# A change to a kernel

A Trainium2 kernel in raw Bass for eight cores. Each change is traced through the code before it is run; then its result is given, and at the end why.

## The inputs

From the reference program:

~~~python
D_MODEL = 2048
BATCH = 1
SEQ = 512
DEPTH = 1
CHUNK = 64
Q_BLOCK = 128
HEAD_DIM = 128
N_HEADS_TOTAL = D_MODEL // HEAD_DIM
N_MEM_HEADS = 4
N_FOX_HEADS = (N_HEADS_TOTAL - N_MEM_HEADS) // 2
N_GDN_HEADS = N_HEADS_TOTAL - N_MEM_HEADS - N_FOX_HEADS
FOX_W = N_FOX_HEADS * HEAD_DIM
GDN_W = N_GDN_HEADS * HEAD_DIM
MEM_W = N_MEM_HEADS * HEAD_DIM
MIX_W = FOX_W + GDN_W + MEM_W
MEM_LEN = 256
CONV_WIDTH = 4
FF_DIM = -(-8 * D_MODEL // (3 * 256)) * 256
NORM_EPS = 1e-6
_SIZES = (FOX_W, FOX_W, FOX_W, N_FOX_HEADS,
          3 * GDN_W, GDN_W, N_GDN_HEADS, N_GDN_HEADS,
          MEM_W)
IN_COLS = sum(_SIZES)
SPLITS = tuple(int(s) for s in np.cumsum(_SIZES)[:-1])
kernel_name = "hymba_fox_gdn_memory_layer"
_drawn_inputs = setup_inputs
def setup_inputs(seed: int = 0) -> dict:
    key = jax.random.key(seed)
    ks = jax.random.split(key, 24)
    nrm = lambda k, shape, s: jax.random.normal(k, shape, jnp.float32) * s
    gain = lambda k, shape: 1.0 + 0.02 * jax.random.normal(k, shape, jnp.float32)
    dt = jnp.exp(jax.random.uniform(ks[9], (DEPTH, N_GDN_HEADS), jnp.float32,
                                    minval=math.log(1e-3), maxval=math.log(1e-1)))
    return {
        "x": nrm(ks[0], (BATCH, SEQ, D_MODEL), 1.0),
        "mem": nrm(ks[1], (BATCH, MEM_LEN, D_MODEL), 1.0),
        "norm_mix": gain(ks[2], (DEPTH, D_MODEL)),
        "w_in": nrm(ks[3], (DEPTH, D_MODEL, IN_COLS), D_MODEL ** -0.5),
        "fox_f_bias": 2.0 + 0.1 * jax.random.normal(ks[4], (DEPTH, N_FOX_HEADS), jnp.float32),
        "fox_q_norm": gain(ks[5], (DEPTH, HEAD_DIM)),
        "fox_k_norm": gain(ks[6], (DEPTH, HEAD_DIM)),
        "gdn_conv": nrm(ks[7], (DEPTH, CONV_WIDTH, 3 * GDN_W), CONV_WIDTH ** -0.5),
        "gdn_a_log": jnp.log(jax.random.uniform(ks[8], (DEPTH, N_GDN_HEADS), jnp.float32, minval=1.0, maxval=16.0)),
        "gdn_dt_bias": dt + jnp.log(-jnp.expm1(-dt)),
        "gdn_out_norm": gain(ks[10], (DEPTH, HEAD_DIM)),
        "mem_norm": gain(ks[11], (DEPTH, D_MODEL)),
        "w_mem_kv": nrm(ks[12], (DEPTH, D_MODEL, 2 * MEM_W), D_MODEL ** -0.5),
        "mem_q_norm": gain(ks[13], (DEPTH, HEAD_DIM)),
        "mem_k_norm": gain(ks[14], (DEPTH, HEAD_DIM)),
        "w_out": nrm(ks[15], (DEPTH, MIX_W, D_MODEL), MIX_W ** -0.5),
        "norm_ffn": gain(ks[16], (DEPTH, D_MODEL)),
        "w_gate_up": nrm(ks[17], (DEPTH, D_MODEL, 2 * FF_DIM), D_MODEL ** -0.5),
        "w_down": nrm(ks[18], (DEPTH, FF_DIM, D_MODEL), FF_DIM ** -0.5),
    }
def setup_inputs(seed=0):
    import zlib
    import numpy as np
    out = dict(_drawn_inputs(seed))
    spreads = {}
    factors = {'norm_mix': 3.78,
     'fox_f_bias': 109.816,
     'fox_q_norm': 8.0,
     'fox_k_norm': 8.0,
     'gdn_out_norm': 6.664,
     'mem_norm': 8.0,
     'mem_q_norm': 8.0,
     'mem_k_norm': 8.0,
     'norm_ffn': 11.683}
    for name, (base, spread) in spreads.items():
        noise = np.random.default_rng([zlib.crc32(name.encode()), seed]).standard_normal(out[name].shape)
        drawn = base * np.exp(spread * noise) if base else spread * noise
        out[name] = __import__('jax').numpy.asarray(drawn.astype(out[name].dtype))
    for name, factor in factors.items():
        out[name] = (out[name] * factor).astype(out[name].dtype)
    return out
~~~

## The kernel

This version passes the check below. Parts that the changes do not touch are left out, as marked.

~~~python
from contextlib import ExitStack
from dataclasses import dataclass
import numpy as np
import concourse.bass as bass
from concourse import mybir
F32 = mybir.dt.float32
F32R = mybir.dt.float32r
ALU = mybir.AluOpType
ACT = mybir.ActivationFunctionType
AX = mybir.AxisListType
P = 128
N_CORES = 8
D_MODEL = 2048
SEQ = 512
OWN = SEQ // N_CORES
# ... lines 16 to 18 left out
CHUNK = 64
# ... lines 20 to 30 left out
NCH = SEQ // CHUNK
assert OWN == CHUNK
ROW_G = N_FOX
N_PAIRS = N_GDN // 2
# ... lines 35 to 40 left out
NG = N_FOX + 2 * N_GDN
# ... lines 42 to 53 left out
SLOT = 1024
SCRATCH = 256
UPG = KD // 2
VPG = 2 * UPG
OUT_UNIT0 = N_GROUPS * UPG
# ... lines 59 to 71 stand in the diff
N_CG = D_MODEL // 512
RAW = 4
RAW_BIG = 8
SPL = 3
# ... lines 76 to 89 left out
GU_END = [max(i for i, p in enumerate(FFN) if p[0] == "gu" and p[1] == c) for c in range(N_CHUNKS)]
# ... lines 91 to 97 left out
N_PROJ = sum(b[0] < OUT_UNIT0 for b in BLOCKS)
EARLY_PLACES = ["extra0", "extra1", "own0", "own1", "ring1", "spare", "own2"]
# ... lines 100 to 113 left out
BLOCK_OF = {u: i for i, b in enumerate(BLOCKS) for u in b}
CONST = {}
def const_array():
    t = np.arange(P)
    r, c = t[:, None] % CHUNK, np.arange(CHUNK)[None, :]
# ... lines 119 to 130 left out
    at = 0
# ... lines 132 to 144 left out
PAR = {}
# ... lines 146 to 152 left out
def build(nc, x, mem, w_proj, w_out, w_gate_up, w_down, const, gate_mats, par, mask, keep, carry, gate_rows, out):
    ctx = ExitStack()
    with ctx:
        at = [1024 + SCRATCH]
        def place(name, cols, dt=F32, offset=None):
            if offset is None:
                offset = at[0]
                at[0] += -(-4 * cols // 32) * 32
            return nc.alloc_sbuf_tensor_at(name, [P, cols], dt, offset=offset)
        x_at = at[0]
# ... lines 163 to 168 left out
        split_at = at[0]
# ... lines 170 to 172 left out
        assert at[0] - split_at == 4 * 3 * 2 * SLOT
        m_at = at[0]
# ... lines 175 to 187 left out
        res_at = at[0] - 4 * TT * D_MODEL
# ... lines 189 to 200 left out
        qs, q2, q_sq2, orn = (pair_of(part_of(2 * OWN)) for _ in range(4))
        a_sb, dqk = (part_of(OWN) for _ in range(2))
        o_sq = qs.rearrange("p a t -> p (a t)")
        work = place("work", 6 * SLOT)
# ... lines 205 to 212 stand in the diff
        lt = work[:, 5632:6144].rearrange("p (c j) -> p c j", c=NCH)
        cin_k, cin_v = res_t[:, 0:SEQ + HALO], res_t[:, SEQ + HALO:2 * (SEQ + HALO)]
        @dataclass
        class HeadTiles:
# ... lines 217 to 231 left out
        early_tiles = HeadTiles(cols_of(work, 2048, SEQ), cols_of(work, 2560, SEQ), cols_of(work, 4096, OWN + SEQ),
                                cols_of(work, 4672, OWN), cols_of(work, 3072, OWN + SEQ), cols_of(work, 5120, SEQ),
                                cols_of(work, 3648, TT * OWN), cols_of(work, 0, SEQ))
# ... lines 235 to 239 left out
        h_gain = work[:, 0:1024].rearrange("p (k t) -> p k t", k=KD)
        gu_tok, silu_gate = work[:, 1024:1536], work[:, 1536:1792].rearrange("p (f t) -> p f t", f=4)
        h_sq = [work[:, 1792 + 512 * i:2304 + 512 * i] for i in range(2)]
        fold = work[:, 2816:2944]
        keep_t = work[0:NG, 5120:5632]
        rows, carry_t = work[0:NG, 1024:1536], work[0:NG, 1536:2048]
        gate_m = work[:, 3072:4096].rearrange("p (i c) -> p i c", i=8)
        mem_in = work[:, 1024:1024 + MT * D_MODEL].rearrange("p (t c) -> p t c", t=MT)
# ... lines 248 to 251 left out
        gz = work[0:NG, 0:SEQ]
        gl = work[0:NG, SEQ:2 * SEQ]
        nc_row_t = place("nc_row", SEQ)
        nc_row = nc_row_t[0:OWN]
        gb_row = place("gb_row", SEQ)[:, :].rearrange("p (c j) -> p c j", c=NCH)
# ... lines 257 to 260 left out
        K = {n: cst[:, a:b] for n, (a, b) in CONST.items()}
# ... lines 262 to 265 left out
        A = {n: prm[:, a:b] for n, (a, b) in PAR.items()}
        gate_w = A["gate_w"].rearrange("p (k c) -> p k c", k=KD)
        conv_w = A["conv"].rearrange("p (s h j) -> p s h j", s=3, h=N_GDN)
# ... lines 269 to 275 left out
        coef = small(1)
# ... lines 277 to 282 left out
        kdf = small(nc8).rearrange("p (h c) -> p h c", h=N_PAIRS)
# ... lines 284 to 298 left out
        q_root = small(1 + N_MEM)
        comb = small(2)
        assert at[0] <= 224 * 1024, at[0]
        psum = ctx.enter_context(nc.psum_tensor("psum", [P, 8 * 512], F32))
# ... lines 303 to 309 stand in the diff
        two = lambda t, i: t[:, 2 * SLOT * i:2 * SLOT * i + 2 * SLOT]
        places = {f"big{i}": two(big_raw, i // 2 + RAW_BIG // 2 * (i % 2)) for i in range(RAW_BIG)}
        places |= {"spare": two(res_t, 3), "own2": two(own_raw, 0)}
        for i in range(2):
# ... lines 314 to 317 left out
        def sem(name):
            if name not in sems:
                sems[name] = ctx.enter_context(nc.semaphore(name))
            return sems[name]
# ... lines 322 to 350 left out
        def head_visit(t):
            out_ = []
            for n, (kind, h) in enumerate(GROUPS):
# ... lines 354 to 356 left out
                if 0 <= v < (GDN_VISITS if kind == "gdn" else 16):
                    out_.append((n, kind, h, v))
            return out_
# ... lines 360 to 368 stand in the diff
            return 10 if n < N_GROUPS - 1 else 9
        def turn_visit(n):
            return 13 if n < N_GROUPS - 1 else 11
# ... lines 372 to 382 left out
        def own_ready_for(eng, what, h):
            eng.wait_ge(sem("own_ready"), 1 + max(i for i, (w, h0) in enumerate(OWN_COLS) if w == what and h0 <= h))
        def bcl(ap, n):
            return ap.unsqueeze(2).to_broadcast([ap.shape[0], ap.shape[1], n])
        block = ctx.enter_context(nc.Block())
        @block.sync
        def _(sp):
# ... lines 390 to 415 left out
            first, early = N_PROJ + len(EARLY_PLACES), N_PROJ - 8
            for b in [*range(early), *range(N_PROJ, first), *range(early, N_PROJ), *range(first, len(BLOCKS))]:
# ... lines 418 to 426 left out
        def _(pe):
            mm = nc.tensor.matmul
# ... lines 429 to 486 left out
            def own_mms(u, g, k, a):
                hi, lo = w_tiles(u, a, a + OWN_W)
                dst = bank[0][:, 0:OWN_W]
                if OWN_COLS[g][0] == "gq":
                    ts_ = slice(SEQ - P, SEQ)
                    mm(dst, x_hi[:, k, ts_], hi, start=(k == 0), stop=False)
                    mm(dst, x_hi[:, k, ts_], lo, start=False, stop=False)
                    return mm(dst, x_lo[:, k, ts_], hi, start=False, stop=(k == KD - 1))
# ... lines 495 to 497 left out
            def own_turn(i):
                pe.wait_ge(sem("own_copied"), i + 1)
                pe.wait_ge(sem("const_in"), 16)
                for j in range(2):
                    if OWN_COLS[i][0] == "gq":
                        dst, fold = bank[0][:, j * P:j * P + OWN + HALO], K["ident"][:, P - OWN - HALO:P]
                    else:
                        dst, fold = bank[0][:, j * OWN:j * OWN + OWN], K["ident64"]
                    last = mm(dst, own_tok[:, j * HD:j * HD + HD], fold, start=True, stop=True)
# ... lines 507 to 536 left out
                last.then_inc(unit_done, 1)
            def banks_free(n):
                if n == 0:
                    pe.wait_ge(sem("gate_exps"), 1)
# ... lines 541 to 548 stand in the diff
                tl = tiles_of(n)
                pe.wait_ge(sem("sq_ready"), refined(n) + 1)
                if kind == "fox":
                    mm(T[0][:, OWN0:SEQ], K["ones"], tl.q_sq, start=True, stop=True)
                else:
                    mm(T[0][0:OWN, 0:1], tl.q_sq, K["ones"][:, 0:1], start=True, stop=True)
                nk = MEM_LEN if kind == "mem" else SEQ
                mm(T[1][:, 0:nk], ones_r[:, :], k_sq_hi[:, 0:nk], start=True, stop=False)
                mm(T[1][:, 0:nk], ones_r[:, :], k_sq_lo[:, 0:nk], start=False, stop=True) \
                    .then_inc(sem("ssq_ready"), 1)
            def mem_side(n, h, v):
# ... lines 560 to 563 left out
                if v == 7:
                    for t in range(MT):
                        last = nc.tensor.transpose(T[2][:, t * P:t * P + P], tl.v_all[:, t * P:t * P + P], K["ident"])
                    last.then_inc(sem("tok_ready"), 1)
                if v == 8:
# ... lines 569 to 571 left out
                    mm(T[0][0:OWN, 0:MEM_LEN], mq[:, h, :], tl.k_all[:, 0:MEM_LEN], start=True, stop=True) \
                        .then_inc(sem("mem_scores"), 1)
                if v == turn_visit(n):
                    pe.wait_ge(sem("mem_probs"), h + 1)
                    for i in range(MT):
                        last = nc.tensor.transpose(T[1][:, i * OWN:i * OWN + OWN], tl.pr[:, i * P:i * P + P],
                                                   K["ident"][0:OWN, 0:OWN])
                    last.then_inc(sem("mem_turned_p"), 1)
                if v == turn_visit(n) + 1:
                    pe.wait_ge(sem("mem_pt"), h + 1)
                    pe.wait_ge(sem("vtok_ready"), refined(n) + 1)
                    for i in range(MT):
                        last = mm(T[2][:, 0:OWN], tl.vtok[:, i, :], tl.pt[:, i * OWN:i * OWN + OWN], start=(i == 0),
                                  stop=(i == MT - 1))
                    last.then_inc(sem("mem_pv"), 1)
            def fox_side(n, h, v):
# ... lines 588 to 591 left out
                if v == 7:
                    for t in range(TT):
                        last = nc.tensor.transpose(T[2][:, t * P:t * P + P], tl.v_all[:, t * P:t * P + P], K["ident"])
                    last.then_inc(sem("tok_ready"), 1)
                if v == 8:
                    pe.wait_ge(sem("qn_ready"), refined(n) + 1)
                    pe.wait_ge(sem("kn_ready"), refined(n) + 1)
                    mm(T[0][0:OWN, :], tl.qn, tl.k_all, start=True, stop=True).then_inc(sem("fox_scores"), 1)
# ... lines 600 to 605 left out
                if v == turn_visit(n) + 1:
                    pe.wait_ge(sem("fox_pt"), h + 1)
                    pe.wait_ge(sem("vtok_ready"), refined(n) + 1)
                    for i in range(TT):
                        last = mm(T[2][:, 0:OWN], tl.vtok[:, i, :], tl.pt[:, i * OWN:i * OWN + OWN], start=(i == 0),
                                  stop=(i == TT - 1))
                    last.then_inc(sem("fox_pv"), 1)
            def gdn_side(n, h, v):
# ... lines 614 to 616 left out
                rows = [slice(64 * a, 64 * a + 64) for a in range(2)]
                if v == 3:
# ... lines 619 to 621 left out
                    for c in range(NCH):
                        for a in range(2):
                            last = mm(T[2][rows[a], 64 * c:64 * c + 64], k2[:, c, a], k2[:, c, a], start=True, stop=True)
                    last.then_inc(sem("gram_ready"), 1)
                    for c in range(NCH):
                        nc.tensor.transpose(T[c // 4][:, c % 4 * P:c % 4 * P + P],
                                                   k2[:, c].rearrange("p a t -> p (a t)"), K["ident"])
                if v == 5:
# ... lines 630 to 632 left out
                    for c in range(NCH):
                        last = nc.tensor.transpose(bank[3 + 4 * (c // 4)][:, c % 4 * P:c % 4 * P + P],
                                                   v2[:, c].rearrange("p a t -> p (a t)"), K["ident"])
                    last.then_inc(sem("v_turned"), 1)
                l, second = level(v)
                if 1 <= l <= 5 and not second:
# ... lines 639 to 641 left out
                    else:
                        pe.wait_ge(sem("inv_updated"), 5 * p + l - 1)
                    for c in range(NCH):
                        for s in rows:
                            last = mm(y_ps[s, 64 * c:64 * c + 64], coup[s, (l - 1) % 2, c], inv[s, 0, c], start=True, stop=True)
                    last.then_inc(sem("y_ready"), 1)
                    if l == 1:
                        pe.wait_ge(sem("v_scaled"), p + 1)
                        for a in range(2):
                            last = mm(at_ps[rows[a], :], k2[:, NCH - 1, a], q2[:, a], start=True, stop=True)
                        last.then_inc(sem("at_ready"), 1)
                if 1 <= l <= 5 and second:
                    pe.wait_ge(sem("y_copied"), 5 * p + l)
                    if l == 1:
                        pe.wait_ge(sem("at_scaled"), p + 1)
                    for c in range(NCH):
                        for s in rows:
# ... lines 659 to 679 stand in the diff
                    pe.wait_ge(sem("b_copied"), NCH * p + NCH - c)
                    if c == NCH - 1:
                        pe.wait_ge(sem("k_scaled"), p + 1)
                    if c > 0:
                        for a, s in enumerate(rows):
                            last = mm(q_ps[a], kbg[s, c], b_sb[s, c], start=True, stop=True)
                        last.then_inc(sem("q_ready"), 1)
                    else:
                        for i in range(NCH):
# ... lines 689 to 695 stand in the diff
            def out_unit(j):
                u, (i, hf) = OUT_UNIT0 + j, OUT[j]
                kind, h = MIX[i]
                pe.wait_ge(sem(kind + "_mixed"), h // 2 + 1 if kind == "gdn" else h + 1)
# ... lines 700 to 733 left out
            for hf in range(2):
                pe.wait_ge(sem("h_added"), hf + 1)
                for b in range(4):
                    last = nc.tensor.transpose(bank[4 + hf][:, P * b:P * b + P], resid[hf][:, P * b:P * b + P], K["ident"])
                last.then_inc(sem("h_turned"), 1)
            def h_sum():
                pe.wait_ge(sem("part_sq"), 2)
                pe.wait_ge(sem("fold_made"), 1)
                mm(bank[7][:, 0:1], fold, ss2[:, 0:1], start=True, stop=False)
                mm(bank[7][:, 0:1], fold, ss2[:, 1:2], start=False, stop=True).then_inc(sem("ss2_sum"), 1)
# ... lines 744 to 768 left out
        def _(act):
# ... lines 770 to 775 left out
            def hi_half(u):
# ... lines 777 to 783 left out
                fn(w_hi[:, s:s + unit_cols(u)], raw_unit(u), ACT.Copy).then_inc(hi_done, 1)
# ... lines 785 to 807 left out
            def x_split(k):
                act.wait_ge(sem("x_turned"), k + 1)
                fn(x_hi[:, k, :], x_bank(k), ACT.Copy, scale=A["norm_mix"][:, k:k + 1]).then_inc(sem("x_hi_done"), 1)
            def mem_split(j):
                act.wait_ge(sem("mem_turned"), j + 1)
                for k in (2 * j, 2 * j + 1):
                    fn(um_hi[:, k, :], mem_bank(j)[:, (k % 2) * 256:(k % 2) * 256 + 256], ACT.Copy,
                       scale=A["mem_norm"][:, k:k + 1]).then_inc(sem("mem_hi_done"), 1)
            def take_k(n, kind, h):
# ... lines 817 to 820 left out
                fn(dst, bank[1][:, 0:w], ACT.Copy).then_inc(sem("bank1_taken"), 1)
            def own_copy(g):
# ... lines 823 to 825 left out
                fn(own_tok, bank[0][:, 0:OWN_W], ACT.Copy).then_inc(sem("own_copied"), 1)
            def own_take(i):
# ... lines 828 to 836 left out
                fn(dst, src, ACT.Silu if what == "z" else ACT.Copy).then_inc(sem("own_ready"), 1)
                if what == "z":
                    roots_table()
            def squares(n, kind, h):
# ... lines 841 to 851 left out
                fn(k_sq_hi[:, 0:nk], tl.k_sq[:, 0:nk], ACT.Copy).then_inc(sem("sq_hi_done"), 1)
            def factors(n, kind):
# ... lines 854 to 860 left out
                inv_root(q_root[0:OWN, n:n + 1], T[0][0:OWN, 0:1], 1.0 / HD).then_inc(sem("rn_ready"), 1)
            def mem_side(n, h, v):
# ... lines 863 to 867 left out
                if v == exp_visit(n):
                    act.wait_ge(sem("mem_max"), h + 1)
                    fn(tl.pr[:, 0:MEM_LEN], T[0][0:OWN, 0:MEM_LEN], ACT.Exp, scale=q_root[0:OWN, n:n + 1], bias=nmx,
                       accum_out=rsum).then_inc(sem("mem_exp"), 1)
                if v == turn_visit(n):
                    act.wait_ge(sem("mem_turned_p"), h + 1)
                    fn(tl.pt[:, 0:MT * OWN], T[1][:, 0:MT * OWN], ACT.Copy).then_inc(sem("mem_pt"), 1)
            def fox_side(n, h, v):
# ... lines 876 to 886 left out
                if v == exp_visit(n):
                    act.wait_ge(sem("fox_max"), h + 1)
                    fn(tl.pr, tl.pr, ACT.Exp, bias=nmx, accum_out=rsum).then_inc(sem("fox_exp"), 1)
                if v == turn_visit(n):
                    act.wait_ge(sem("fox_turned_p"), h + 1)
                    fn(tl.pt, T[1][:, 0:TT * OWN], ACT.Copy).then_inc(sem("fox_pt"), 1)
            def gdn_side(n, h, v):
                p, a = divmod(h, 2)
                if v == 0 and a == 0:
# ... lines 896 to 899 left out
                    for i in range(2):
                        act.dma_start(gb_row[64 * i:64 * i + 64].rearrange("p c j -> p (c j)"),
# ... lines 902 to 904 left out
                if v == 2:
                    act.wait_ge(sem("conv_step"), 3 * TAPS * h + 2 * TAPS)
                    fn(q2[:, a], q2[:, a], ACT.Silu)
                    fn(k2[:, :, a], k2[:, :, a], ACT.Silu).then_inc(sem("k_silu"), 1)
# ... lines 909 to 914 left out
                if v == 5:
                    act.wait_ge(sem("ss_ready"), p + 1)
                    fn(k_ln, k_ss, ACT.Ln, bias=eps).then_inc(sem("k_ln"), 1)
                    act.wait_ge(sem("f_args"), p + 1)
                    fn(f_exp, f_arg, ACT.Exp)
# ... lines 920 to 926 stand in the diff
                    act.wait_ge(sem("k_silu"), h + 1)
                    fn(q_sq2, q2, ACT.Square, scale=HD * EPS ** 0.5)
                l, second = level(v)
# ... lines 930 to 955 stand in the diff
                fn(gl, gl, ACT.Ln, bias=K["ones"][0:NG, 0:1]).then_inc(sem("gate_ln"), 1)
            def gate_factors():
                act.wait_ge(sem("gate_sums"), 1)
                act.dma_start(mask_t, mask).then_inc(sem("mask_in"), 16)
                act.wait_ge(sem("gate_sums_read"), 1)
                fn(egl, bank[5][:, 6 * n4:8 * n4].rearrange("p (j t h) -> p j t h", j=2, t=TT), ACT.Exp)
                fn(kdf, g_suffix, ACT.Exp).then_inc(sem("gate_exps"), 1)
            for k in range(4):
                x_split(k)
            for t in range(OUT_VISIT0 + N_OUT_VISITS):
# ... lines 966 to 975 left out
                if t == 4:
                    act.wait_ge(sem("wg_clear"), 1)
                    fn(wg[:, :, 0:NG], gate_w, ACT.Copy).then_inc(sem("gate_w_hi"), 1)
# ... lines 979 to 986 left out
                if t == VPG:
                    act.wait_ge(sem("gates_ready"), 1)
                    fn(gz, bank[3][WG_LO:WG_LO + NG, :], ACT.Copy).then_inc(sem("gates_low"), 1)
# ... lines 990 to 995 left out
                if t == VPG + 3:
                    act.wait_ge(sem("rows_summed"), 1)
                    act.dma_start(gate_rows[0:NG, :], rows).then_inc(sem("rows_stored"), 16)
# ... lines 999 to 1019 left out
            for c in range(N_CHUNKS):
# ... lines 1021 to 1023 left out
                fn(gu_tok, bank[c % 2], ACT.Copy, scale=r2).then_inc(sem("gu_copied"), 1)
# ... lines 1025 to 1030 left out
        def _(dve):
            tt, ts, stt, copy = (nc.vector.tensor_tensor, nc.vector.tensor_scalar, nc.vector.scalar_tensor_tensor,
# ... lines 1033 to 1038 left out
            def lo_half(u):
# ... lines 1040 to 1043 left out
                tt(w_lo[:, s], raw_unit(u), w_hi[:, s].bitcast(F32), ALU.subtract).then_inc(lo_done, 1)
# ... lines 1045 to 1054 left out
            def take_v(n, kind, h):
# ... lines 1056 to 1063 left out
                copy(dst, bank[2][:, 0:w]).then_inc(sem("bank2_taken"), 1)
# ... lines 1065 to 1079 left out
            def scale_probs(kind, n, h, w):
# ... lines 1081 to 1083 left out
                ts(pr[:, 0:w], pr[:, 0:w], rrec, None, ALU.mult).then_inc(sem(kind + "_probs"), 1)
            def mem_side(n, h, v):
# ... lines 1086 to 1090 left out
                if v == 7:
                    dve.wait_ge(sem("tok_ready"), refined(n) + 1)
                    copy(tl.vtok[:, 0:MT, :].rearrange("p t d -> p (t d)"), T[2][:, 0:MEM_LEN]).then_inc(sem("vtok_ready"), 1)
                if v == 9:
                    dve.wait_ge(sem("mem_scores"), h + 1)
                    link(nc.vector.tensor_reduce(mx, T[0][0:OWN, 0:MEM_LEN], AX.X, ALU.max))
                    stt(nmx, mx, -1.0, q_root[0:OWN, n:n + 1], ALU.mult, ALU.mult).then_inc(sem("mem_max"), 1)
                if v == exp_visit(n) + 1:
                    scale_probs("mem", n, h, MEM_LEN)
                if v == turn_visit(n) + 1:
                    dve.wait_ge(sem("mem_pv"), h + 1)
                    copy(mix[:, MIX.index(("mem", h)), :], T[2][:, 0:OWN]).then_inc(sem("mem_mixed"), 1)
            def fox_side(n, h, v):
                tl = tiles_of(n)
                if v == NORM + 1:
                    refine_roots(n, "fox")
                    stt(tl.qn, fq[:, h, :], comb[:, 1:2], tl.q_sq, ALU.mult, ALU.mult).then_inc(sem("qn_ready"), 1)
                if v == 6:
                    dve.wait_ge(sem("nc_row_in"), 16 * (h + 1))
                    dve.wait_ge(sem("mask_in"), 16)
                    tt(tl.ncb, mask_t, nc_row, ALU.subtract).then_inc(sem("ncb_ready"), 1)
                if v == 7:
                    dve.wait_ge(sem("tok_ready"), refined(n) + 1)
                    copy(tl.vtok.rearrange("p t d -> p (t d)"), T[2]).then_inc(sem("vtok_ready"), 1)
                if v == 8:
                    dve.wait_ge(sem("ncb_ready"), h + 1)
                    dve.wait_ge(sem("fox_scores"), h + 1)
                    link(nc.vector.tensor_tensor_reduce(tl.pr, T[0][0:OWN, :], tl.ncb, 1.0, -3e38, ALU.add, ALU.max, mx))
                    ts(nmx, mx, -1.0, None, ALU.mult).then_inc(sem("fox_max"), 1)
                if v == exp_visit(n) + 1:
                    scale_probs("fox", n, h, SEQ)
                if v == turn_visit(n) + 1:
                    dve.wait_ge(sem("fox_pv"), h + 1)
                    copy(mix[:, MIX.index(("fox", h)), :], T[2][:, 0:OWN]).then_inc(sem("fox_mixed"), 1)
            def inv_turn():
                flat = [inv[:, w].rearrange("p c j -> p (c j)") for w in range(2)]
                return nc.vector.transpose(flat[0], flat[1])
            def conv(n, h, v):
# ... lines 1129 to 1138 left out
                for step in range(4 * v, 4 * v + 4) if v < 2 else range(2 * v + 4, 2 * v + 6):
                    j, s = order[step]
                    w = conv_w[:, s, h, j:j + 1]
                    src, dst = ((gq[:, h, j:j + OWN], q2[:, a]), (by_chunk(cin_k[:, j:j + SEQ]), k2[:, :, a]),
                                (by_chunk(cin_v[:, j:j + SEQ]), v2[:, :, a]))[s]
                    if j == 0:
                        ins = ts(dst, src, w, None, ALU.mult)
                    else:
                        dve.wait_ge(sem("conv_step"), 3 * TAPS * h + order.index((j - 1, s)) + 1)
                        ins = stt(dst, src, w, dst, ALU.mult, ALU.add)
                    ins.then_inc(sem("conv_step"), 1)
            def gdn_side(n, h, v):
# ... lines 1151 to 1155 left out
                wide = lambda ap: ap.unsqueeze(1).to_broadcast([P, NCH, CHUNK])
                gram = T[2].rearrange("p (c j) -> p c j", c=NCH)
                if v == 4:
                    dve.wait_ge(sem("gram_ready"), p + 1)
                    link(tt(lt, gram, wide(K["ident64"]), ALU.mult))
                    nc.vector.tensor_reduce(k_ss, lt, AX.X, ALU.add).then_inc(sem("ss_ready"), 1)
                if v == 5:
                    dve.wait_ge(sem("k_ln"), p + 1)
                    if p == 0:
                        dve.wait_ge(sem("gate_exps"), 1)
# ... lines 1166 to 1172 stand in the diff
                    tt(lt, gram, dec, ALU.mult).then_inc(sem("lt_ready"), 1)
                    dve.wait_ge(sem("lt_ready"), p + 1)
                    link(tt(inv[:, 1], lt, wide(K["pair0"]), ALU.mult))
                    link(tt(inv[:, 1], wide(K["ident64"]), inv[:, 1], ALU.subtract))
                    inv_turn().then_inc(sem("inv0_turned"), 1)
                    dve.wait_ge(sem("v_turned"), p + 1)
                    for i in (1, 0):
                        cs = slice(4 * i, 4 * i + 4)
                        last = tt(vb[:, cs], bank[3 + 4 * i].rearrange("p (c d) -> p c d", c=4), bcl(f_exp[:, 1, cs], HD), ALU.mult)
                    last.then_inc(sem("v_scaled"), 1)
                    for i in range(2):
                        cs = slice(4 * i, 4 * i + 4)
                        last = tt(kbg[:, cs], T[i].rearrange("p (c d) -> p c d", c=4), bcl(f_exp[:, 0, cs], HD), ALU.mult)
                    last.then_inc(sem("k_scaled"), 1)
                if v == 7:
                    dve.wait_ge(sem("at_ready"), p + 1)
                    dve.wait_ge(sem("qg_exp"), p + 1)
                    tt(a_sb, at_ps, dqk, ALU.mult).then_inc(sem("at_scaled"), 1)
                l, second = level(v)
                if 1 <= l <= 5 and second:
                    dve.wait_ge(sem("xy_ready"), 5 * p + l)
                    x = part(inv[:, 1], l, False)
                    xy = xy_ps.rearrange("p (c g j) -> p c g j", c=NCH, j=1 << l)
                    last = tt(x, x, xy, ALU.subtract)
# ... lines 1197 to 1199 left out
                    last.then_inc(sem("inv_updated"), 1)
                if v in Q_AT:
                    c = Q_AT.index(v)
                    if c > 0:
# ... lines 1204 to 1206 left out
                        for i in range(2):
                            if c == NCH - 1:
                                last = tt(qs[:, i], qs[:, i], q_ps[i], ALU.subtract)
                            else:
# ... lines 1211 to 1217 stand in the diff
                    for i in range(2):
                        last = tt(mix[:, MIX.index(("gdn", 2 * p + i)), :], o_ps[i], orn[:, i], ALU.mult)
                    last.then_inc(sem("gdn_mixed"), 1)
            for t in range(TT):
# ... lines 1222 to 1224 left out
                ts(tokens[:, t, :], tokens[:, t, :], rx[:, tc], None, ALU.mult).then_inc(sem("x_normed"), 1)
# ... lines 1226 to 1228 left out
            stt(comb[:, 0:1], A["mem_q"], SCALE, A["mem_k"], ALU.mult, ALU.mult)
            link(stt(comb[:, 1:2], A["fox_q"], SCALE, A["fox_k"], ALU.mult, ALU.mult))
            def gates_abs():
                dve.wait_ge(sem("gates_low"), 1)
                link(tt(gz, bank[3][0:NG, :], gz, ALU.add))
# ... lines 1234 to 1242 stand in the diff
            def gate_sums():
                dve.wait_ge(sem("gate_sums"), 1)
                for q in range(3):
                    sums = bank[5][:, 2 * q * n4:2 * q * n4 + 2 * n4].rearrange("p (f t h a) -> p a h t f", f=2, t=TT, a=2)
                    for a in range(2):
                        ps = slice(64 * a, 64 * a + 64)
                        last = copy(g3[ps, q].rearrange("p h (t f) -> p h t f", f=2), sums[ps, a])
                last.then_inc(sem("gate_sums_read"), 1)
                dve.wait_ge(sem("gate_sums_read"), 1)
                tt(gb_sum, g_cum, ln_beta, ALU.add)
                link(ts(ngc, g_cum, -1.0, None, ALU.mult))
            for k in range(4):
                x_split(k)
            for t in range(OUT_VISIT0 + N_OUT_VISITS):
# ... lines 1257 to 1266 left out
                if t == 5:
                    dve.wait_ge(sem("gate_w_hi"), 1)
                    tt(wg[:, :, WG_LO:WG_LO + NG], gate_w, wg[:, :, 0:NG].bitcast(F32), ALU.subtract) \
                        .then_inc(sem("gate_w_split"), 1)
                    dve.wait_ge(sem("rm_ready"), 1)
                    for m in range(MT):
                        ts(mem_in[:, m, :], mem_in[:, m, :], rm[:, m:m + 1], None, ALU.mult).then_inc(sem("mem_normed"), 1)
# ... lines 1274 to 1279 left out
                if t == VPG + 2:
                    dve.wait_ge(sem("gate_logs"), 1)
                    dve.wait_ge(sem("carry_in"), 16)
                    nc.vector.tensor_tensor_scan(rows, carry_t, gl, 0.0, ALU.mult, ALU.add).then_inc(sem("rows_summed"), 1)
                if t == VPG + 6:
                    dve.wait_ge(sem("gates_turned"), 1)
                    copy(ga.rearrange("p t c -> p (t c)"), bank[3][:, 0:TT * NG]).then_inc(sem("gates_by_token"), 1)
# ... lines 1287 to 1290 left out
            for hf in range(2):
                dve.wait_ge(unit_done, FFN_UNIT0 - 1 + hf)
                tt(resid[hf], bank[hf], resid[hf], ALU.add).then_inc(sem("h_added"), 1)
            for hf in range(2):
                dve.wait_ge(sem("h_turned"), hf + 1)
                ks = slice(8 * hf, 8 * hf + 8)
                gain = A["norm_ffn"][:, ks].rearrange("p (q b) -> p q b", q=2).unsqueeze(3).to_broadcast([P, 2, 4, OWN])
                tt(h_gain[:, ks, :].rearrange("p (q b) t -> p q b t", q=2),
                   bank[4 + hf].rearrange("p (b q t) -> p q b t", b=4, q=2), gain, ALU.mult).then_inc(sem("h_gained"), 1)
            dve.wait_ge(sem("r2_ready"), 1)
            refine(r2, r_work[:, 0:1], bank[7][:, 0:1], EPS * D_MODEL, 1.0 / D_MODEL).then_inc(sem("r2_refined"), 1)
            for c in range(N_CHUNKS):
                dve.wait_ge(sem("gate_silu"), c + 1)
                turned = bank[2 + c % 2].rearrange("p (f s t) -> p f s t", f=4, s=2)
                tt(act_prod[:, c % 2], turned[:, :, 1, :], silu_gate, ALU.mult).then_inc(sem("act_mult"), 1)
            for hf in range(2):
                dve.wait_ge(unit_done, N_UNITS - 4 * (1 - hf))
                tt(resid[hf], bank[4 + hf], resid[hf], ALU.add).then_inc(sem("out_added"), 1)
        @block.gpsimd
        def _(pool):
            tt, copy = nc.gpsimd.tensor_tensor, nc.gpsimd.tensor_copy
            def norm_k(n):
                tl = tiles_of(n)
                pool.wait_ge(sem("roots_refined"), refined(n) + 1)
                tt(tl.k_all, tl.k_all, tl.k_sq, ALU.mult).then_inc(sem("kn_ready"), 1)
            def squares_lo(n, kind):
                nk = MEM_LEN if kind == "mem" else SEQ
                pool.wait_ge(sem("sq_hi_done"), refined(n) + 1)
                tt(k_sq_lo[:, 0:nk], tiles_of(n).k_sq[:, 0:nk], k_sq_hi[:, 0:nk].bitcast(F32), ALU.subtract).then_inc(sem("sq_ready"), 1)
# ... lines 1320 to 1327 left out
            def couple(p, l):
                tt(coup[:, (l - 1) % 2], lt, K[f"pair{l}"].unsqueeze(1).to_broadcast([P, NCH, CHUNK]), ALU.mult) \
                    .then_inc(sem("coup_ready"), 1)
            def gdn_side(n, h, v):
                p, a = divmod(h, 2)
                if v == 0 and h == 0:
                    pool.wait_ge(unit_done, UPG * (1 + N_MEM))
                    nc.gpsimd.memset(cin_k[:, 0:HALO], 0.0)
                    nc.gpsimd.memset(cin_v[:, 0:HALO], 0.0).then_inc(sem("pads_zero"), 1)
                if v == 3 and a == 0:
# ... lines 1338 to 1345 stand in the diff
                    return
                if v == 6:
                    pool.wait_ge(sem("qg_exp"), p + 1)
                    pool.wait_ge(sem("k_silu"), h + 1)
                    tt(qs, q2, gq_row, ALU.mult).then_inc(sem("qg_ready"), 1)
# ... lines 1351 to 1360 left out
            for k in range(KD):
                pool.wait_ge(sem("x_split"), k + 1)
                copy(x_own[:, k, 0:OWN], x_hi[:, k, OWN0:].bitcast(F32))
                copy(x_own[:, k, OWN:P], x_lo[:, k, OWN0:].bitcast(F32)).then_inc(sem("x_own_ready"), 1)
            pool.wait_ge(sem("par_in"), 16)
            pool.wait_ge(sem("const_in"), 16)
            copy(ones_r[:, :], K["ones"]).then_inc(sem("ones_ready"), 1)
            for t in range(OUT_VISIT0 + N_OUT_VISITS):
                g, start = divmod(t, VPG)
                if start == 1 and 0 < g <= N_OWN and OWN_COLS[g - 1][0] == "z":
                    pool.wait_ge(sem("own_ready"), g)
                    z = zg[:, OWN_COLS[g - 1][1]:OWN_COLS[g - 1][1] + 2, :]
                    nc.gpsimd.tensor_scalar(z, z, A["gdn_out"], 1.0, ALU.mult, ALU.mult).then_inc(sem("zg_ready"), 1)
# ... lines 1374 to 1376 left out
            copy(fold[:, 0:OWN], K["ident64"])
            copy(fold[:, OWN:P], K["ident64"]).then_inc(sem("fold_made"), 1)
def kernel(x, mem, norm_mix, w_in, fox_f_bias, fox_q_norm, fox_k_norm, gdn_conv, gdn_a_log, gdn_dt_bias,
# ... lines 1380 to 1384 left out
    tiles = lambda v: np.asarray(v)[0].reshape(-1, P).T
    rows = lambda *v: np.concatenate(v + (np.zeros(P - NG, np.float32),)).reshape(P, 1)
    zeros, ones = np.zeros(N_GDN, np.float32), np.ones(N_GDN, np.float32)
    gate_cols = np.concatenate([a["w_in"][:, C_FF:C_FF + N_FOX], a["w_in"][:, C_GA:C_GA + 2 * N_GDN]], 1)
    parts = dict(
# ... lines 1390 to 1393 left out
        gate_bias=rows(np.asarray(fox_f_bias)[0], np.asarray(gdn_dt_bias)[0], zeros),
        gate_sign=rows(-ones, ones, -ones),
        a_log=rows(zeros, np.asarray(gdn_a_log)[0], zeros),
# ... lines 1397 to 1439 left out
~~~

## The check

Each version is built for the chip and then run in the instruction-level simulator with its race detector on. The run must end, and the outputs must be finite and agree with the reference within bounds. A version can fail by a data race, a semaphore race, a deadlock, NaN or inf, wrong values, a read of memory that it has not written, or a refusal by the build. The simulator fills memory that was never written with NaN and refuses most reads of bytes that still belong to an earlier tile.

## Change 1, to the kernel above

~~~diff
--- before.py
+++ after.py
@@ -59,13 +59,13 @@
 OUT_VISIT0 = VPG * N_GROUPS
 N_OUT = 2 * KD
 PREP_UNITS = 6
-GDN_VISITS = 43
+GDN_VISITS = 37
 N_OUT_VISITS = GDN_VISITS
 def out_units(v):
     early = N_OUT - 4
     if v == N_OUT_VISITS - 1:
         return range(early, N_OUT)
-    at = lambda i: 2 * i if i <= PREP_UNITS else min(early, 2 * PREP_UNITS + (i - PREP_UNITS) // 2)
+    at = lambda i: 2 * i if i <= PREP_UNITS else min(early, 2 * PREP_UNITS + 4 * (i - PREP_UNITS) // 7)
     return range(at(v), at(v + 1))
 FFN_UNIT0 = OUT_UNIT0 + N_OUT
 N_CHUNKS = FF // 512
@@ -205,8 +205,10 @@
         kv2 = work[:, 0:2048].rearrange("p (s a t) -> p s a t", a=2, t=CHUNK)
         k2, v2 = kv2[:, 0:NCH], kv2[:, NCH:2 * NCH]
         vb = work[:, 1024:2048].rearrange("p (c d) -> p c d", c=NCH)
+        k_tok = work[:, 0:1024].rearrange("p (c d) -> p c d", c=NCH)
         kbg = work[:, 2048:3072].rearrange("p (c d) -> p c d", c=NCH)
         coup = work[:, 3072:4096].rearrange("p (l c j) -> p l c j", l=2, c=NCH)
+        m_t = work[:, 3072:4096].rearrange("p (a c j) -> p a c j", a=2, c=NCH)
         inv = work[:, 4096:5120].rearrange("p (w c j) -> p w c j", w=2, c=NCH)
         yb = work[:, 5120:5632].rearrange("p (c j) -> p c j", c=NCH)
         dec = b_sb = yb
@@ -303,7 +305,7 @@
         bank = [psum[:, 512 * b:512 * b + 512] for b in range(8)]
         T = bank[4:7]
         y_ps, xy_ps, at_ps = T[2], bank[7][:, 0:256], bank[7][:, 256:256 + OWN]
-        a_ps, b_ps = bank[3][:, 0:OWN], bank[3][:, OWN:2 * OWN]
+        b_ps = bank[3][:, OWN:2 * OWN]
         q_ps = [bank[3][:, 2 * OWN:3 * OWN], bank[7][:, 0:OWN]]
         o_ps = [bank[3][:, 3 * OWN:4 * OWN], bank[7][:, OWN:2 * OWN]]
         or_ps = bank[7][:, P:2 * P]
@@ -360,9 +362,8 @@
         def refined(n):
             return sum(kind != "gdn" for kind, _ in GROUPS[:n])
         NORM = 4
-        A_AT = [37 - 3 * c for c in range(NCH - 1)] + [7]
-        B_AT = [38 - 3 * c for c in range(NCH - 1)] + [17]
-        Q_AT = [39 - 3 * c for c in range(NCH - 1)] + [18]
+        B_AT = [32 - 2 * c for c in range(NCH - 1)] + [17]
+        Q_AT = [33 - 2 * c for c in range(NCH - 1)] + [18]
         def level(v):
             return (v - 5) // 2, (v - 5) % 2
         def exp_visit(n):
@@ -541,8 +542,7 @@
                     pe.wait_ge(sem("ones_ready"), 1)
                 elif GROUPS[n - 1][0] == "gdn":
                     pairs = GROUPS[n - 1][1] // 2 + 1
-                    pe.wait_ge(sem("k_scaled"), pairs)
-                    pe.wait_ge(sem("y_copied"), 5 * pairs)
+                    pe.wait_ge(sem("m_copied"), 2 * pairs)
                 else:
                     pe.wait_ge(sem(GROUPS[n - 1][0] + "_mixed"), GROUPS[n - 1][1] + 1)
             def norms(n, kind):
@@ -659,21 +659,18 @@
                             xy = xy_ps[s, 32 * c:32 * c + 32].rearrange("p (g j) -> p g j", j=1 << l)
                             last = mm(xy, yb[s, c], part(inv[s, 1, c], l, False), start=True, stop=True)
                     last.then_inc(sem("xy_ready"), 1)
-                if v in A_AT[:NCH - 1]:
-                    c = A_AT.index(v)
-                    pe.wait_ge(sem("q_new"), (NCH - 1) * p + NCH - 1 - c)
-                    for a in range(2):
-                        last = mm(a_ps[rows[a], :], k2[:, c, a], qs[:, a], start=True, stop=True)
-                    last.then_inc(sem("a_ready"), 1)
                 if v in B_AT:
                     c = B_AT.index(v)
                     if c == NCH - 1:
                         pe.wait_ge(sem("inv_updated"), 5 * p + 5)
                         pe.wait_ge(sem("at_scaled"), p + 1)
+                        for s in rows:
+                            last = mm(b_ps[s, :], inv[s, 1, c], a_sb[s, :], start=True, stop=True)
                     else:
-                        pe.wait_ge(sem("a_copied"), (NCH - 1) * p + NCH - 1 - c)
-                    for s in rows:
-                        last = mm(b_ps[s, :], inv[s, 1, c], a_sb[s, :], start=True, stop=True)
+                        pe.wait_ge(sem("m_copied"), 2 * p + 2)
+                        pe.wait_ge(sem("q_new"), (NCH - 1) * p + NCH - 1 - c)
+                        for a in range(2):
+                            last = mm(b_ps[rows[a], :], m_t[:, a, c], qs[:, a], start=True, stop=True)
                     last.then_inc(sem("b_ready"), 1)
                 if v in Q_AT:
                     c = Q_AT.index(v)
@@ -689,7 +686,14 @@
                             for a, s in enumerate(rows):
                                 last = mm(o_ps[a], vb[s, i], b_sb[s, i], start=(i == 0), stop=(i == NCH - 1))
                         last.then_inc(sem("o_ready"), 1)
-                if v == 40:
+                if v == 18:
+                    pe.wait_ge(sem("inv_scaled"), p + 1)
+                    pe.wait_ge(sem("k_tok"), p + 1)
+                    for c in range(NCH - 1):
+                        for a, s in enumerate(rows):
+                            last = mm(T[a][:, 64 * c:64 * c + 64], k_tok[s, c], inv[s, 0, c], start=True, stop=True)
+                    last.then_inc(sem("m_ready"), 1)
+                if v == 34:
                     pe.wait_ge(sem("o_squared"), p + 1)
                     mm(or_ps, K["ones"], q_sq2.rearrange("p a t -> p (a t)"), start=True, stop=False)
                     mm(or_ps, K["ones"], o_sq, start=False, stop=True).then_inc(sem("or_sum"), 1)
@@ -920,7 +924,7 @@
                     act.wait_ge(sem("dec_arg"), p + 1)
                     fn(dec, dec, ACT.Exp).then_inc(sem("decay"), 1)
                 if v == 6:
-                    act.wait_ge(sem("gb_masked"), p + 1)
+                    act.wait_ge(sem("gb_masked"), 2 * p + 2)
                     fn(dqk, dqk, ACT.Exp, bias=ngc[:, p, NCH - 1:NCH])
                     act.wait_ge(sem("g_rows_in"), 64 * (p + 1))
                     fn(gq_row, gq_row, ACT.Exp).then_inc(sem("qg_exp"), 1)
@@ -930,26 +934,32 @@
                 if 1 <= l <= 5 and not second:
                     act.wait_ge(sem("y_ready"), 5 * p + l)
                     fn(yb.rearrange("p c j -> p (c j)"), y_ps, ACT.Copy).then_inc(sem("y_copied"), 1)
-                if v in A_AT[:NCH - 1]:
-                    c = A_AT.index(v)
-                    act.wait_ge(sem("a_ready"), (NCH - 1) * p + NCH - 1 - c)
-                    fn(a_sb, a_ps, ACT.Copy, scale=kdf[:, p, c:c + 1]).then_inc(sem("a_copied"), 1)
+                if v == 8:
+                    act.wait_ge(sem("at_ready"), p + 1)
+                    act.wait_ge(sem("k_scaled"), p + 1)
+                    for i in range(2):
+                        last = fn(k_tok[:, 4 * i:4 * i + 4], T[i].rearrange("p (c d) -> p c d", c=4), ACT.Copy)
+                    last.then_inc(sem("k_tok"), 1)
+                if v == 18:
+                    act.wait_ge(sem("m_ready"), p + 1)
+                    fn(m_t[:, 0, 0:NCH - 1], T[0][:, 0:64 * (NCH - 1)].rearrange("p (c j) -> p c j", j=CHUNK), ACT.Copy) \
+                        .then_inc(sem("m_copied"), 1)
                 if v in B_AT:
                     c = B_AT.index(v)
                     act.wait_ge(sem("b_ready"), NCH * p + NCH - c)
                     fn(b_sb[:, c], b_ps, ACT.Copy).then_inc(sem("b_copied"), 1)
-                if v == 40:
+                if v == 34:
                     act.wait_ge(sem("o_ready"), p + 1)
                     for i in range(2):
                         last = fn(o_sq[:, OWN * i:OWN * i + OWN], o_ps[i], ACT.Square)
                     last.then_inc(sem("o_squared"), 1)
-                if v == 41:
+                if v == 35:
                     act.wait_ge(sem("or_sum"), p + 1)
                     flat = orn.rearrange("p a t -> p (a t)")
                     link(fn(flat, or_ps, ACT.Ln, scale=1.0 / HD, bias=K["eps_o"]))
                     fn(flat, flat, ACT.Exp, scale=-0.5).then_inc(sem("or_ready"), 1)
             def gate_exps():
-                fn(coef, A["a_log"], ACT.Exp).then_inc(sem("rates"), 1)
+                fn(coef, A["a_log"], ACT.Exp)
                 act.wait_ge(sem("gate_abs"), 1)
                 link(fn(gl, gl, ACT.Exp, scale=-1.0))
                 act.wait_ge(sem("const_in"), 16)
@@ -1166,7 +1176,7 @@
                     tt(f_arg[:, 0], gb_sum[:, p], k_ln, ALU.subtract)
                     stt(f_arg[:, 1], k_ln, -0.5, ln_beta[:, p], ALU.mult, ALU.add).then_inc(sem("f_args"), 1)
                     dve.wait_ge(sem("f_args"), p + 1)
-                    dve.wait_ge(sem("gb_masked"), p + 1)
+                    dve.wait_ge(sem("gb_masked"), 2 * p + 2)
                     tt(dec, bcl(f_arg[:, 0], CHUNK), gb_row, ALU.subtract).then_inc(sem("dec_arg"), 1)
                 if v == 6:
                     dve.wait_ge(sem("decay"), p + 1)
@@ -1211,7 +1221,14 @@
                                 last = stt(qs[:, i], qs[:, i], egl[:, c % 2, c // 2, 2 * p + i:2 * p + i + 1], q_ps[i],
                                            ALU.mult, ALU.subtract)
                         last.then_inc(sem("q_new"), 1)
-                if v == 41:
+                if v == 17:
+                    dve.wait_ge(sem("inv_updated"), 5 * p + 5)
+                    tt(inv[:, 0], inv[:, 1], bcl(kdf[:, p], CHUNK), ALU.mult).then_inc(sem("inv_scaled"), 1)
+                if v == 19:
+                    dve.wait_ge(sem("m_ready"), p + 1)
+                    copy(m_t[:, 1, 0:NCH - 1], T[1][:, 0:64 * (NCH - 1)].rearrange("p (c j) -> p c j", j=CHUNK)) \
+                        .then_inc(sem("m_copied"), 1)
+                if v == 35:
                     dve.wait_ge(sem("or_ready"), p + 1)
                     dve.wait_ge(sem("zg_ready"), p + 1)
                     link(tt(orn, orn, zg[:, 2 * p:2 * p + 2], ALU.mult))
@@ -1234,9 +1251,8 @@
                 link(ts(gz, gz, A["gate_bias"][0:NG], A["gate_sign"][0:NG], ALU.add, ALU.mult))
                 stt(gl, gz, -1.0, gz, ALU.mult, ALU.max).then_inc(sem("gate_abs"), 1)
             def gates_log():
-                dve.wait_ge(sem("rates"), 1)
+                dve.wait_ge(sem("gate_ln"), 1)
                 link(ts(coef, coef, -1.0, None, ALU.mult))
-                dve.wait_ge(sem("gate_ln"), 1)
                 dve.wait_ge(sem("keep_in"), 16)
                 link(stt(gl, gz, 0.0, gl, ALU.max, ALU.add))
                 stt(gl, gl, coef[0:NG, :], keep_t, ALU.mult, ALU.mult).then_inc(sem("gate_logs"), 1)
@@ -1338,8 +1354,8 @@
                     if p > 0:
                         pool.wait_ge(sem("gdn_mixed"), p)
                     pool.wait_ge(sem("g_rows_in"), 64 * (p + 1))
-                    tt(dqk, gb_row[:, NCH - 1], K["neg_u"], ALU.add).then_inc(sem("dqk_arg"), 1)
-                    pool.wait_ge(sem("dqk_arg"), p + 1)
+                    tt(dqk, gb_row[:, NCH - 1], K["neg_u"], ALU.add).then_inc(sem("gb_masked"), 1)
+                    pool.wait_ge(sem("gb_masked"), 2 * p + 1)
                     tt(gb_row, gb_row, K["neg_l"].unsqueeze(1).to_broadcast([P, NCH, CHUNK]), ALU.subtract) \
                         .then_inc(sem("gb_masked"), 1)
                 if a == 0:
~~~

### Trace

1. Hunks in order.
- `GDN_VISITS` 43→37, with a new slope in `out_units`.
- New views: `k_tok` = work 0:1024, on top of `k2`; `m_t` = work 3072:4096, on top of `coup`. `a_ps` is dropped.
- `A_AT` is gone; `B_AT` is 32,30,…,20 and 17; `Q_AT` is 33,31,…,21 and 18.
- `banks_free` waits for `m_copied` only.
- PE: the A stage is removed, B for c<7 uses `m_t` and `qs`, and a product into T[0], T[1] comes at v 18. The norm sum moves 40→34.
- ACT: `gb_masked` target becomes 2p+2, `k_tok` copy at v 8, T[0] copy at v 18, late stages at 34 and 35. `rates` is removed.
- DVE: `inv[:, 0]` scaled at v 17, T[1] copy at v 19, final stage at 35, `rates` wait removed.
- Pool: `dqk_arg` is folded into `gb_masked`.

2. `out_units`. `early` = 28. at(6)=12, at(7)=12+4//7=12, at(8)=12+8//7=13, at(20)=12+56//7=20, at(34)=12+112//7=28, at(35)=28, at(36)=min(28,29)=28. Visit 36 = `N_OUT_VISITS - 1` gives 28..31. All 32 units occur once and in order. `gdn_mixed` is produced at v 35 and 35 < 37, so the stage still runs. The order in `OUT` and `GROUPS` is left out.

3. Algebra. The old form was a = K q, scaled per token by `kdf[:, p, c]`, then b = inv1ᵀ a. The new T[a] block has lhsT `k_tok[s, c]` [64 tok,128 d] and rhs `inv[s, 0, c]` [64 tok,64 j], giving [128 d,64 j] = Kᵀ diag(kdf) inv1. Then `mm(b_ps[rows[a], :], m_t[:, a, c], qs[:, a])` gives inv1ᵀ diag(kdf) K q, with shape [64,64]. The value is the same. `bcl(kdf[:, p], CHUNK)` is [P,8,64], which matches `inv[:, 1]`. `kdf` is ready because DVE waited for `gate_exps` at v 5, p 0. Chunk 7 keeps the old route through `a_sb`, which is correct because the product covers only c = 0..6.

4. `k_tok` over `k2`. Does anything still read `k2` at v 8? Readers are the gram products and transposes at v 3, and the `at_ps` product at v 7. ACT waits `at_ready >= p+1`, incremented by the last `at_ps` matmul. The Trainium skill's tensor engine page says MATMULs complete in program order, so the v 3 reads are over too. The only later reader was the removed A stage. The source T[0], T[1] was transposed at v 3 and nothing of this pair rewrites it before v 18 (`y_ps` is T[2]). DVE read T[0], T[1] for `kbg`; ACT waits `k_scaled`, so the two do not meet in a bank. The transposed layout is [(a t), d] at `c % 4 * P` in T[c//4], and the `"p (c d) -> p c d", c=4` view copied into `4i:4i+4` matches it.

5. When does the next pair's `conv` rewrite work 0:1024? It is on DVE, whose stream has already waited for `m_ready` of pair p at v 19. That covers PE's reads of `k_tok`, and PE had waited for ACT's write through `k_tok >= p+1`.

6. `inv[:, 0]` at v 17. PE's last read of it is the level 5 product at v 15. DVE waited `xy_ready >= 5p+5` at v 16, and that comes later on PE. DVE also waits for its own `inv_updated >= 5p+5` before reading `inv[:, 1]`. PE's chunk 7 B at v 17 only reads `inv[:, 1]`. PE at v 18 waits `inv_scaled`.

7. `m_t` over `coup`. The last read of `coup` is level 5, v 15. ACT and DVE write `m_t` after `m_ready`, so after that read. The next writer is Pool's `couple` for the next pair; Pool waited `gdn_mixed >= p` at v 3 of the even head, which follows every B product. Could other tiles lie in 3072:4096 from v 18 to 32? `early_tiles` has several ranges there, and which groups use it is left out, as is the other tile set. `gate_m` belongs to the gate phase. No printed line shows a collision.

8. T[0], T[1] at v 18. Different row tiles (a=0, a=1) write different banks, T[0] and T[1]; the PSUM page of the Trainium skill says that different row tiles cannot access the same bank at the same time. Every product is `start=True, stop=True`, so no open sum is cleared. ACT then reads T[0] and DVE reads T[1]: different banks. The width is 7·64=448, inside a bank. PE overwrites only after `k_tok` (ACT's reads) and after `inv_scaled`, which DVE issues after its `kbg` reads and after the `k_scaled` increment PE awaits in Q at v 18.

9. `banks_free` lost `k_scaled` and `y_copied`. `m_copied >= 2*pairs` implies `m_ready`, before which PE had waited `k_scaled`. PE itself waits `y_copied >= 5p+5` at v 16, before anything in the next group writes T[2]. Can `m_copied` deadlock it? v 18 and 19 are visits 2 and 3 of the next group. The printed T writes of a group start at v 3 (gram) or in `norms`, whose roots DVE refines at `NORM + 1` = 5. PE's v 18 product is issued before that, and neither copy waits on anything later from PE. The exact call is left out.

10. Is `m_copied`, raised by ACT and DVE, ambiguous? Each raises it once per pair. The target 2p+2 needs both; the pair p+1 raises need `m_ready` p+2, which PE issues after passing 2p+2. No partial target is waited for.

11. Chain counts, p=0: B7 at 17, `b_ready` 1, `b_copied` 1; Q7 at 18, DVE `q_new` 1. B6 at 20 waits `m_copied` 2 (v 18, 19) and `q_new` 7−6=1. Q6 at 21 waits `b_copied` 2. B5 at 22 waits `q_new` 2 from v 21. B0 at 32 waits `q_new` 7; Q0 at 33 waits `b_copied` 8 and gives `o_ready`. Visit 34 squares and sums, 35 finishes. Bank 3: PE's B follows DVE's read through `q_new`, and PE's Q follows ACT's read through `b_copied`. Each handover is waited for.

12. `a_sb`: ACT no longer writes it; DVE writes at v 7 and PE reads at v 17 after `at_scaled`.

13. `gb_masked`: Pool raises to 2p+1 after `dqk`, waits, raises to 2p+2 after `gb_row`. ACT reads `dqk` and DVE reads `gb_row` at 2p+2. Pair p+1 starts only after `gdn_mixed >= p+1`, so there is no early crossing.

14. `rates`: does `gate_ln` cover `coef`? The `coef` Exp is ahead of the Ln on ACT, whose queue is strict FIFO, and the Ln follows a `link` and further waits. DVE now waits `gate_ln` before touching `coef`. Four names leave (`a_ready`, `a_copied`, `rates`, `dqk_arg`) and four arrive (`m_copied`, `inv_scaled`, `k_tok`, `m_ready`), so the semaphore count is level.

15. Weighing: no printed line leads to a failure. The riskiest access is ACT's write of `k_tok` over `k2`, closed by `act.wait_ge(sem("at_ready"), p + 1)`. Next is the reuse of T[0], T[1] at v 18, closed by PE's waits for `k_tok` and `inv_scaled` there, and by `m_copied` in `banks_free` against the next group's writes. What remains is the hidden tile placement in work 3072:4096 and hidden visit schedules. The forecast is that the version passes.

Verdict before the run: it passes the check (chance of passing: 82 in 100).

### Result

The version passed the check. It also gave the right result on a Trainium2 chip.

## Why change 1 passed

A near version deadlocked:

~~~text
DeadlockException: Deadlock detected!
simulate(): machine quiescent with 29 timeline(s) still parked — deadlock:
  core 0 I-371: parked on SemWait { wait: SyncWait { sync_type: semaphore, id: 126, ant_name: Some("unit_done"), wait_mode: sem_ge_imm, wait_value: Some(160), wait_reg: None }, receive_overhead_ns: 0 }
  core 0 I-4224: parked on SemWait { wait: SyncWait { sync_type: semaphore, id: 202, ant_name: Some("h_added"), wait_mode: sem_ge_imm, wait_value: Some(2), wait_reg: None }, receive_overhead_ns: 29 }
[cut]
~~~

From that version to this one:

~~~diff
--- before.py
+++ after.py
@@ -66,5 +66,5 @@
     if v == N_OUT_VISITS - 1:
         return range(early, N_OUT)
-    at = lambda i: 2 * i if i <= PREP_UNITS else min(early, 2 * PREP_UNITS + (i - PREP_UNITS) // 2)
+    at = lambda i: 2 * i if i <= PREP_UNITS else min(early, 2 * PREP_UNITS + 4 * (i - PREP_UNITS) // 7)
     return range(at(v), at(v + 1))
 FFN_UNIT0 = OUT_UNIT0 + N_OUT
~~~

The place most easily broken is the schedule of output units, since `GDN_VISITS = 37` also sets `N_OUT_VISITS`. The last visit returns `range(early, N_OUT)` = 28..31 whatever came before, so the earlier visits must end exactly at `early` = 28. The new line gives at(36) = min(28, 12 + 120 // 7) = min(28, 29) = 28: units 0..27, then 28..31, all 32 once.

The near version kept `(i - PREP_UNITS) // 2`. There at(36) = 12 + 30 // 2 = 27, so visits 0..35 yield units 0..26, and visit 36 starts at 28. Unit 27 is never issued. With 43 visits the same old line was safe: at(42) = min(28, 12 + 18) = 28.

The message fits. With 16 groups of 8 units and 32 output units, `FFN_UNIT0` is 160. `dve.wait_ge(unit_done, FFN_UNIT0 - 1 + hf)` wants 160 at hf = 1; 31 output units bring the count to 159. So the second `h_added` never comes, and the wait for `h_added` 2 parks. The message does not name the engine of I-371. Its number is far below that of I-4224, the PE wait for `h_added` 2, while the DVE code is written after the PE code, so I-371 may be a wait for the same count in the left-out lines of the sync block, and the DVE wait may be among the lines that were cut. That PE is parked at `h_added` 2 shows that `h_added` 1 came, so `unit_done` did reach 159.

The deciding rule comes from the code: the visit ranges must join without a gap, because `unit_done` counts every unit.

The trace in hindsight. The forecast was right. Step 2 decided it: it evaluated at(34), at(35) and at(36) and joined them to "28..31", which is exactly where the near version loses unit 27. Step 15 looked for the main risk elsewhere, but step 2 had already closed this one. Steps 5, 7 and 9 rested on left-out lines: the spacing of pairs, the tile placement in work 3072:4096, and the exact call of `banks_free`. The pass settles these for the simulator, and the right result on the chip agrees for the run made there.

To carry over. When a visit count is cut and the last visit takes a fixed tail of the work, evaluate the range function at the last index and check that it equals the start of the tail, since a gap of one unit leaves a counted wait one short.
